# A change to a kernel

A Trainium2 kernel in raw Bass. Each change is traced through the code before it is run; then its result is given, and at the end why.

## The inputs

From the reference program:

~~~python
D_MODEL = 1024
BATCH = 1
SEQ = 256
DEPTH = 2
N_MIXERS = 2
N_META = 16
GDN_HEADS = 8
GDN_HEAD_DIM = 128
GDN_WIDTH = GDN_HEADS * GDN_HEAD_DIM
GDN_CONV = 4
CHUNK = 64
META_PAD = (-N_META) % CHUNK
SC_WIDTH = D_MODEL
SC_CONV = 3
D_FF = 2816
FFN_CONV = 3
N_LAYERS_A = (DEPTH + 1) // 2
N_LAYERS_B = DEPTH // 2
ALPHA = (2.0 * DEPTH) ** 0.25
BETA_INIT = (8.0 * DEPTH) ** -0.25
LN_EPS = 1e-5
RMS_EPS = 1e-6
L2_EPS = 1e-6
DEPTH_2 = 1
FOURIER_GROUPS = 4
FOURIER_WIDTH = D_MODEL // 2
FOURIER_GROUP_DIM = FOURIER_WIDTH // FOURIER_GROUPS
MLA_HEADS = 8
QK_NOPE_DIM = 64
QK_ROPE_DIM = 32
V_HEAD_DIM = (D_MODEL // 2) // MLA_HEADS
Q_LORA_RANK = 384
KV_LORA_RANK = 256
Q_BLOCK = 128
ROPE_THETA = 10000.0
NORM_EPS = 1e-6
N_ADA = 9
W_IN_COLS = FOURIER_WIDTH + Q_LORA_RANK + KV_LORA_RANK + QK_ROPE_DIM + 2 * D_MODEL
SPLIT_1 = FOURIER_WIDTH
SPLIT_2 = SPLIT_1 + Q_LORA_RANK
SPLIT_3 = SPLIT_2 + KV_LORA_RANK
SPLIT_4 = SPLIT_3 + QK_ROPE_DIM
_drawn_inputs = setup_inputs
def setup_inputs(seed=0):
    out = dict(first_inputs(seed))
    for name, value in second_inputs(seed + 1).items():
        if name != "x":
            out[name + "_2"] = value
    return out
def setup_inputs(seed=0):
    import zlib
    import numpy as np
    out = dict(_drawn_inputs(seed))
    spreads = {}
    factors = {'a_norm': 8.0,
     'ada_b_2': 4.644,
     'ffn1_norm_2': 8.0,
     'mix_norm_2': 8.0,
     'q_norm_2': 8.0,
     'w_q_up_2': 8.0,
     'kv_norm_2': 8.0,
     'w_kv_up_2': 4.573,
     'w_mla_out_2': 4.599,
     'ffn2_norm_2': 64.0,
     'final_norm_2': 8.847}
    for name, (base, spread) in spreads.items():
        noise = np.random.default_rng([zlib.crc32(name.encode()), seed]).standard_normal(out[name].shape)
        drawn = base * np.exp(spread * noise) if base else spread * noise
        out[name] = __import__('jax').numpy.asarray(drawn.astype(out[name].dtype))
    for name, factor in factors.items():
        out[name] = (out[name] * factor).astype(out[name].dtype)
    return out
~~~

## The kernel

This version passes the check below. Parts that the changes do not touch are left out, as marked.

~~~python
from contextlib import ExitStack
import numpy as np
import concourse.bass as bass
from concourse import mybir
F32 = mybir.dt.float32
F32R = mybir.dt.float32r
I32 = mybir.dt.int32
ALU = mybir.AluOpType
ACT = mybir.ActivationFunctionType
AX = mybir.AxisListType
P = 128
D = 1024
KT = D // P
SEQ = 256
META = 16
TOK = SEQ + META
D_FF = 2816
FT = D_FF // P
HEADS = 8
# ... lines 20 to 23 left out
LN_EPS, RMS_EPS, L2_EPS, NORM_EPS = 1e-5, 1e-6, 1e-6, 1e-6
SM_SCALE = 96 ** -0.5
# ... lines 26 to 32 left out
SLOTS = 4
# ... lines 34 to 38 left out
        self.name, self.first, self.units, self.blocks = name, first, units, blocks
def plan():
    first, out = 0, []
    for name, units, blocks in [
        ("a_in", 32, KT), ("a_out", 8, KT), ("up0", 2 * FT, KT), ("down0", 16, SLOT_BLOCKS),
        ("b_cx", 16, KT), ("b_gate", 8, KT), ("b_out", 8, KT), ("up1", 2 * FT, KT), ("down1", 16, SLOT_BLOCKS),
        ("up2", 2 * FT, KT), ("down2", 16, SLOT_BLOCKS), ("mix", 48, KT),
        ("up3", 2 * FT, KT), ("down3", 16, SLOT_BLOCKS),
    ]:
        out.append(Phase(name, first, units, blocks))
        first += units
    return out
PHASES = plan()
PH = {p.name: p for p in PHASES}
UNITS = PHASES[-1].first + PHASES[-1].units
BLOCKS_AFTER = {p.name: q.blocks for p, q in zip(PHASES, PHASES[1:])}
ADA_OPS = 9 * KT
# ... lines 56 to 61 stand in the diff
RHS_AT = {"x": 0, "gdn": 8, "ln0": 16, "ln1": 24, "ln2": 32, "rms0": 40, "rms1": 48, "rms2": 56}
C_IDENT, C_MEAN, C_ONES, C_CAUSAL, C_CAUSAL_META, C_SAME_META, C_LEVEL = range(7)
C_PAIR = C_LEVEL
N_CONST = C_LEVEL + LEVELS
_at = 0
def _place(n):
# ... lines 68 to 70 left out
V_ACONV = _place(24 * 4)
# ... lines 72 to 86 left out
def build(nc, io):
    ctx = ExitStack()
    with ctx:
        sem = lambda name: ctx.enter_context(nc.semaphore(name))
        base = (nc.sbuf_base + 63) // 32 * 32
        spot = [base]
        def at(name, shape, dt, offset):
            return nc.alloc_sbuf_tensor_at(name, shape, dt, offset=offset)
# ... lines 95 to 101 left out
        hf = new("hf", [P, KT, TOK])
        xb_at = spot[0]
        xb = new("xb", [P, KT, TOK])
        hhi = new("hhi", [P, KT, TOK], F32R)
        hlo_at = spot[0]
        hlo = new("hlo", [P, KT, TOK], F32R)
        sqb = at("sqb", [P, KT, TOK], F32, hlo_at)
        arena = spot[0]
        ahi = new("ahi", [P, FT, N_F0], F32R)
        alo = new("alo", [P, FT, N_F0], F32R)
        acc = new("acc", [P, 9, D])
        ring_at = spot[0]
        ring = new("ring", [P, 2, D])
        tb = new("tb", [P, 2, TOK])
        ab = new("ab", [P, 2, TOK])
        sb = new("sb", [P, 2, TOK])
        cm = new("cm", [P, N_CONST, P])
        vec = new("vec", [P, N_VEC])
        small = new("small", [P, 512])
# ... lines 121 to 123 left out
        spot[0] = arena
# ... lines 125 to 141 left out
        spot[0] = arena
# ... lines 143 to 149 left out
        qt = new("qt", [P, HEADS, SEQ])
        kt_ = new("kt", [P, HEADS, SEQ])
        vt = new("vt", [P, 2, 512])
        pf = new("pf", [P, 2, 4, SEQ])
        rot = at("rot", [P, HEADS, SEQ], F32, ring_at)
# ... lines 155 to 161 stand in the diff
        pr = at("pr", [P, 2, 2, SEQ], F32, ring_at)
        pt = at("pt", [P, 2, 2, SEQ], F32, ring_at + 4 * SEQ * 4)
        outb = at("outb", [P, KT, SEQ], F32, arena)
        cs = at("cs", [P, 2, SEQ], F32, small_end)
        pos = at("pos", [P, SEQ], I32, small_end)
        ps = [ctx.enter_context(nc.psum_tensor(f"ps{i}", [P, 512], F32)) for i in range(8)]
        raw_loaded = [sem(f"raw_loaded{s}") for s in range(SLOTS)]
        hi_split = sem("hi_split")
        lo_split = sem("lo_split")
        unit_done = sem("unit_done")
        tiles_read = sem("tiles_read")
        ld_x, ld_small, ld_cm, ld_ada = sem("ld_x"), sem("ld_small"), sem("ld_cm"), [sem("ld_ada0"), sem("ld_ada1")]
        ada_done = sem("ada_done")
        rhs_hi, rhs_ready = sem("rhs_hi"), sem("rhs_ready")
        a_tap, a_conv, a_act = sem("a_tap"), sem("a_conv"), sem("a_act")
        f_tap, f_conv, f_gate, hid_hi, hid_ready = sem("f_tap"), sem("f_conv"), sem("f_gate"), sem("hid_hi"), sem("hid_ready")
        mean_mm, xc_ready, sq_ready, var_mm, y_ready, hf_ready = (sem(n) for n in ("mean_mm", "xc_ready", "sq_ready", "var_mm", "y_ready", "hf_ready"))
        sum_ready, guess_ready, eps_ready = sem("sum_ready"), sem("guess_ready"), sem("eps_ready")
        dve_step, act_step = sem("dve_step"), sem("act_step")
        out_done = sem("out_done")
        sums = sb[:, 1, :]
# ... lines 183 to 186 left out
        mm_ab, ab_ready, mm_gate, g_dve, g_act, gl_ready, mm_cum = (sem(n) for n in ("mm_ab", "ab_ready", "mm_gate", "g_dve", "g_act", "gl_ready", "mm_cum"))
        sq_gdn, mm_norm, cols_ready, d_diff, d_exp, m_ready = (sem(n) for n in ("sq_gdn", "mm_norm", "cols_ready", "d_diff", "d_exp", "m_ready"))
        mm_gb, mm_cb, mm_tr, tr_read, mm_x, x_ready, mm_y, tu_ready, gu0_ready, mm_t0 = (sem(n) for n in ("mm_gb", "mm_cb", "mm_tr", "tr_read", "mm_x", "x_ready", "mm_y", "tu_ready", "gu0_ready", "mm_t0"))
        mm_v0, v0_read, vm_ready, mm_s0, mm_o0, s_ready = (sem(n) for n in ("mm_v0", "v0_read", "vm_ready", "mm_s0", "mm_o0", "s_ready"))
        mm_ks, r_ready, mm_vn, vn_ready, mm_ds, mm_o, o_read, og_ready = (sem(n) for n in ("mm_ks", "r_ready", "mm_vn", "vn_ready", "mm_ds", "mm_o", "o_read", "og_ready"))
# ... lines 192 to 198 stand in the diff
        def wide(x):
            return x[:].rearrange("p a n -> p (a n)")[:, 0:2 * SEQ]
        def col(i):
            return vec[:, bass.ds(i, 1)]
        def eps_of(eps):
            c = 316 + (eps == RMS_EPS)
            return small[:, c:c + 1]
        def ln_shift(i):
# ... lines 207 to 212 stand in the diff
            return lambda m: small[:, 3 * KT * i + m:3 * KT * i + m + 1]
        def blocks_at(kind, b0, n):
            at_ = kind * MB * P + b0 * P
            return kvq[:, at_:at_ + n * P] if b0 < MB else kvqm[:, kind * P:(kind + 1) * P]
        def S_(i):
            return small[:, i * NBLK:(i + 1) * NBLK]
        def split_hi(act, t, s, blocks):
            if not blocks:
                return
            act.wait_ge(raw_loaded[s], t * 16 + 16)
            if not isinstance(t, int) or t:
                act.wait_ge(unit_done, t * SLOTS + (s + 1 - SLOTS))
            nc.scalar.activation(whi[:, s, 0:blocks * P], raw[:, s, 0:blocks * P], ACT.Copy).then_inc(hi_split, 1)
        def split_lo(dve, t, s, blocks):
            if not blocks:
                return
            dve.wait_ge(hi_split, t * SLOTS + (s + 1))
            nc.vector.tensor_tensor(wlo[:, s, 0:blocks * P], raw[:, s, 0:blocks * P],
                                    whi[:, s, 0:blocks * P], ALU.subtract).then_inc(lo_split, 1)
        def steps(eng, phase, body):
            t0, n = phase.first // SLOTS, phase.units // SLOTS
            after = BLOCKS_AFTER.get(phase.name, 0)
            whole = n if after == phase.blocks else n - 1
            with eng.Fori(0, whole) as i:
                body(i + t0, i, phase.blocks)
            if whole < n:
                body(n - 1 + t0, n - 1, after)
# ... lines 240 to 252 left out
        def _(sp):
            sp.dma_start(vec[:], io["vec"]).then_inc(ld_small, 16)
            sp.dma_start(pos[64:96, :], io["pos"]).then_inc(ld_small, 16)
            sp.dma_start(wab[:], io["w_ab"]).then_inc(ld_small, 16)
            for k in range(KT):
                sp.dma_start(hf[:, k, :], io["x"][:, k, :]).then_inc(ld_x, 16)
            def load(p, t, i):
                for s in range(SLOTS):
                    if not isinstance(t, int) or t:
                        sp.wait_ge(lo_split, t * SLOTS + (s + 1 - SLOTS))
                    sp.dma_start(raw[:, s, 0:p.blocks * P], io["w_" + p.name][i * SLOTS + s]).then_inc(raw_loaded[s], 16)
            for p in PHASES:
                t0, n = p.first // SLOTS, p.units // SLOTS
                begin = 0
                if p.first == 0:
                    load(p, 0, 0)
                    sp.dma_start(cm[:], io["cm"]).then_inc(ld_cm, 16)
                    begin = 1
# ... lines 271 to 277 stand in the diff
        def _(pool):
            pool.wait_ge(tiles_read, 4 + PH["up0"].first)
            nc.gpsimd.memset(acc[:], 0.0).then_inc(ada_done, 1)
            for o in range(2):
                pool.dma_start(ring[:, o, :], io["ada_w"][o]).then_inc(ld_ada[o], 16)
            with pool.Fori(1, ADA_OPS // 2) as i:
# ... lines 284 to 286 left out
            pool.wait_ge(tiles_read, SLOTS + PH["mix"].first)
            pool.dma_start(dft[:], io["dft"]).then_inc(ld_dft, 16)
        @block.scalar
        def _(act):
            mine = Steps(act, act_step)
            def rhs_round(version, k, src, n):
                nc.scalar.activation(hhi[:, k, 0:n], src, ACT.Copy).then_inc(rhs_hi, 1)
            act.wait_ge(ang_ready, 1)
            nc.scalar.activation(cs[64:96, 1, :], tb[64:96, 1, 0:SEQ], ACT.Sin)
            nc.scalar.activation(cs[64:96, 0, :], ab[64:96, 1, 0:SEQ], ACT.Sin).then_inc(cs_ready, 1)
# ... lines 297 to 305 left out
            def a_kvq(i, before=True):
                for s in range(SLOTS):
# ... lines 308 to 311 left out
                    nc.scalar.activation(tb[:, s % 2, :], ps[s][:, 0:TOK], ACT.Copy,
                                         scale=col(u * 4 + (V_ACONV + 3))).then_inc(a_tap, 1)
# ... lines 314 to 351 left out
            for g, (b0, n) in enumerate(GROUPS):
                for kind, (dst, scales) in enumerate([(lambda b: ktm[:, b, :], 15), (lambda b: blocks_at(2, b, 1), 2)]):
                    act.wait_ge(mm_tr, 2 * g + kind + 1)
                    for j in range(n):
                        last = nc.scalar.activation(dst(b0 + j), ps[2 * (g % 2) + kind][:, j * P:(j + 1) * P], ACT.Copy,
                                                    scale=S_(scales)[:, b0 + j:b0 + j + 1])
# ... lines 358 to 392 left out
            def act_splits(phase):
                def body(t, i, blocks):
                    for s in range(SLOTS):
                        split_hi(act, t + 1, s, blocks)
                steps(act, phase, body)
            def act_hidden(name, n, taps=None):
                def body(t, i, blocks):
                    for p in range(2):
                        s0, s1 = 2 * p, 2 * p + 1
                        j = i * 2 + p
                        act.wait_ge(unit_done, t * SLOTS + (s0 + 1))
                        if taps is not None:
                            c = j + CONV_AT[name]
                            nc.scalar.activation(tb[:, p, 0:n], ps[s0][:, 0:n], ACT.Copy, scale=col(j * 3 + taps)).then_inc(f_tap, 1)
                            split_hi(act, t + 1, s0, blocks)
                            act.wait_ge(f_conv, c * 2 + 2)
                            nc.scalar.activation(sb[:, p, 0:n], tb[:, p, 0:n], ACT.Silu).then_inc(f_gate, 1)
                        else:
                            nc.scalar.activation(sb[:, p, 0:n], ps[s0][:, 0:n], ACT.Silu).then_inc(f_gate, 1)
                            split_hi(act, t + 1, s0, blocks)
                        split_hi(act, t + 1, s1, blocks)
                        act.wait_ge(tiles_read, t * SLOTS + (SLOTS + s0 + 2))
                        nc.scalar.activation(ahi[:, j, 0:n], ab[:, p, 0:n], ACT.Copy).then_inc(hid_hi, 1)
                steps(act, PH[name], body)
            def act_square(m, n, src):
                nc.scalar.activation(sqb[:, m, 0:n], src[:, m, 0:n], ACT.Square).then_inc(sq_ready, 1)
            def act_norm(i, n, eps, shift, version=None, src=None, ready=None):
                mine(nc.scalar.activation(small[:, 314:315], eps_of(eps), ACT.Ln))
                if src is not None:
                    for m in range(KT):
                        ready(m)
                        act_square(m, n, src)
                act.wait_ge(var_mm, i + 1)
                mine(nc.scalar.activation(tb[:, 0, 0:n], ps[5][:, 0:n], ACT.Ln, bias=eps_of(eps)))
                mine.after()
# ... lines 428 to 447 stand in the diff
                        for k in range(2):
                            split_hi(act, t + 1, s + k, blocks)
                        m = j * 2 + s // 2
                        act.wait_ge(tiles_read, t * SLOTS + (SLOTS + s + 2))
                        nc.scalar.activation(sqb[:, m, 0:SEQ], hf[:, m, 0:SEQ], ACT.Square).then_inc(sq_ready, 1)
                steps(act, PH[name], body)
            act.wait_ge(eps_ready, 1)
            nc.scalar.activation(small[:, 300:308], vec[:, V_C:V_C + KT], ACT.Silu).then_inc(c_ready, 1)
            act_splits(PH["a_out"])
# ... lines 457 to 460 left out
            def b_cx(t, i, blocks):
                for p in range(2):
                    act.wait_ge(unit_done, t * SLOTS + (2 * p + 1))
                    act.wait_ge(tiles_read, t * SLOTS + (2 * p + SLOTS))
                    nc.scalar.activation(tb[:, p, 0:N_F0], ps[2 * p][:, 0:N_F0], ACT.Copy).then_inc(f_tap, 1)
                    split_hi(act, t + 1, 2 * p, blocks)
                    split_hi(act, t + 1, 2 * p + 1, blocks)
            def b_gate(t, i, blocks):
                for s in range(SLOTS):
                    split_hi(act, t + 1, s, blocks)
                    act.wait_ge(tiles_read, t * SLOTS + (SLOTS + s + 1))
                    nc.scalar.activation(ahi[:, i * SLOTS + s, 0:N_B], ab[:, s % 2, 0:N_B], ACT.Copy).then_inc(hid_hi, 1)
            steps(act, PH["b_cx"], b_cx)
            steps(act, PH["b_gate"], b_gate)
            act_splits(PH["b_out"])
            act_ln(2, N_B, "ln2")
            act_hidden("up1", N_F1, V_FCONV + FT * 3)
            act_splits(PH["down1"])
            act_ln(3, N_F1)
            MIX = PH["mix"]
            M0 = MIX.first // SLOTS
            def mix_splits(u, k=1):
# ... lines 483 to 490 stand in the diff
                act.wait_ge(unit_done, MIX.first + u + 1)
                b_ = ps[u % SLOTS]
                if u == 0:
                    nc.scalar.activation(krot[64:96, :], b_[64:96, 0:SEQ], ACT.Copy).then_inc(tiles_read, 1)
                elif u < X_UF:
                    nc.scalar.activation(lat[:, u - X_LAT, :], b_[:, 0:SEQ], ACT.Copy).then_inc(tiles_read, 1)
                    act.wait_ge(tiles_read, SLOTS + MIX.first + u + 1)
                    nc.scalar.activation(lsq[:, u - X_LAT, :], lat[:, u - X_LAT, :], ACT.Square).then_inc(ls_sq, 1)
                else:
                    nc.scalar.activation(uf[:, u - X_UF, :], b_[:, 0:SEQ], ACT.Copy).then_inc(tiles_read, 1)
                mix_splits(u)
                if u == X_GA - 2:
                    act.wait_ge(lat_v, 1)
                    nc.scalar.activation(wide(ab), wide(tb), ACT.Abs_reciprocal_sqrt).then_inc(lat_guess, 1)
            for j in range(5):
                act.wait_ge(lat_y, j + 1)
                nc.scalar.activation(lhi[:, j, :], lat[:, j, :], ACT.Copy, scale=col(V_QN + j)).then_inc(lat_hi, 1)
# ... lines 508 to 541 left out
            for h in range(HEADS + 2):
                if h < HEADS:
# ... lines 544 to 546 left out
                    for c in range(2):
                        last = nc.scalar.activation(pr[:, h % 2, c, :], ps[4 + h % 2][:, c * SEQ:(c + 1) * SEQ], ACT.Exp,
                                                    scale=SM_SCALE, bias=small[:, 112 + 2 * h + c:113 + 2 * h + c],
# ... lines 550 to 555 left out
                if 0 <= h - 1 < HEADS:
                    g = h - 1
                    act.wait_ge(t_mm, g + 1)
                    if g >= 2:
                        act.wait_ge(o_mm, g - 1)
                    nc.scalar.activation(pt[:, g % 2, :, :], ps[6 + g % 2][:, :].rearrange("p (c n) -> p c n", n=SEQ), ACT.Copy).then_inc(t_read, 1)
                if h >= 2:
                    g = h - 2
                    half = slice((g % 2) * 64, (g % 2) * 64 + 64)
                    act.wait_ge(o_mm, g + 1)
                    nc.scalar.activation(ohi[half, g // 2, :], ps[6 + g % 2][half, 0:SEQ], ACT.Copy).then_inc(o_hi, 1)
            nc.scalar.activation(gates[:, 12:16, :], gates[:, 12:16, :], ACT.Sigmoid).then_inc(gates_ready, 1)
            for u in range(X_MO, X_OUT):
                mix_splits(u)
                act.wait_ge(tiles_read, SLOTS + MIX.first + u + 1)
                m = 2 * (u - X_MO)
                nc.scalar.activation(hhi[:, m:m + 2, 0:SEQ], xb[:, m:m + 2, 0:SEQ], ACT.Copy).then_inc(y_hi, 1)
            for u in range(X_OUT, MIX.units):
# ... lines 574 to 581 stand in the diff
        def _(dve):
            mine = Steps(dve, dve_step)
            def step(instruction):
                mine(instruction)
                mine.after()
            def rsqrt(out, x, n, tmp):
                step(nc.vector.tensor_scalar(out.bitcast(I32), x.bitcast(I32), -0.5, 1597463007.0, ALU.mult, ALU.add))
# ... lines 589 to 592 left out
            def rhs_rest(version, k, src, n):
                dve.wait_ge(rhs_hi, RHS_AT[version] + k + 1)
                nc.vector.tensor_tensor(hlo[:, k, 0:n], src, hhi[:, k, 0:n], ALU.subtract).then_inc(rhs_ready, 1)
            nc.vector.memset(small[:, 0:1], 0.0).then_inc(tiles_read, SLOTS)
# ... lines 597 to 628 left out
            def conv(u, i, s):
                t_ = tb[:, s % 2, :]
# ... lines 631 to 789 left out
            def dve_residual(name, n, off):
                phase = PH[name]
# ... lines 792 to 795 left out
                def body(t, i, blocks, last=False):
                    for s in range(0, SLOTS, per):
                        m = i * (SLOTS // per) + s // per
                        dve.wait_ge(unit_done, t * SLOTS + (s + per))
                        nc.vector.scalar_tensor_tensor(xb[:, m, 0:n], hf[:, m, off:off + n], ALPHA, ps[s][:, 0:n],
                                                       ALU.mult, ALU.add).then_inc(tiles_read, per)
                        dve.wait_ge(tiles_read, t * SLOTS + (SLOTS + s + per))
                        nc.vector.tensor_tensor(sums[:, 0:n], sums[:, 0:n], xb[:, m, 0:n], ALU.add).then_inc(sum_ready, 1)
                        if not last or s < SLOTS - per:
                            rest(t, i, s, blocks)
                            if name in ADA_AT:
                                for j in range(2):
                                    dve_ada(i * 4 + (ADA_AT[name] + s + j), j)
# ... lines 809 to 814 left out
            def dve_hidden(name, n, taps=None):
                def body(t, i, blocks):
                    for p in range(2):
                        s0, s1 = 2 * p, 2 * p + 1
                        j = i * 2 + p
                        if taps is not None:
                            c = j + CONV_AT[name]
                            dve.wait_ge(f_tap, c + 1)
                            nc.vector.scalar_tensor_tensor(tb[:, p, 0:n], ps[s0][:, 1:n + 1], col(j * 3 + (taps + 1)),
                                                           tb[:, p, 0:n], ALU.mult, ALU.add).then_inc(f_conv, 1)
                            dve.wait_ge(f_conv, c * 2 + 1)
                            nc.vector.scalar_tensor_tensor(tb[:, p, 0:n], ps[s0][:, 2:n + 2], col(j * 3 + (taps + 2)),
                                                           tb[:, p, 0:n], ALU.mult, ALU.add).then_inc(f_conv, 1)
                        split_lo(dve, t + 1, s0, blocks)
                        dve.wait_ge(f_gate, j + (GATE_AT[name] + 1))
                        dve.wait_ge(unit_done, t * SLOTS + (s1 + 1))
                        off = 0 if taps is None else 2
                        nc.vector.tensor_tensor(ab[:, p, 0:n], sb[:, p, 0:n], ps[s1][:, off:off + n], ALU.mult).then_inc(tiles_read, 2)
                        if name in ADA_AT:
                            dve_ada(i * 2 + (ADA_AT[name] + p), p)
                        dve.wait_ge(hid_hi, j + (HID_AT[name] + 1))
                        nc.vector.tensor_tensor(alo[:, j, 0:n], ab[:, p, 0:n], ahi[:, j, 0:n], ALU.subtract).then_inc(hid_ready, 1)
                        split_lo(dve, t + 1, s1, blocks)
                steps(dve, PH[name], body)
            def dve_norm(i, n, src, eps, gain, shift, version=None, dst=None, meanwhile=None):
                if i < 4:
                    dve.wait_ge(mean_mm, i + 1)
                    for m in range(KT):
                        nc.vector.tensor_tensor(xb[:, m, 0:n], xb[:, m, 0:n], ps[4][:, 0:n], ALU.subtract).then_inc(xc_ready, 1)
                if meanwhile:
                    meanwhile()
                dve.wait_ge(guess_ready, i + 1)
                v_, y_, t_ = tb[:, 0, 0:n], ab[:, 0, 0:n], sb[:, 0, 0:n]
                step(nc.vector.tensor_tensor(t_, y_, y_, ALU.mult))
                step(nc.vector.scalar_tensor_tensor(v_, ps[5][:, 0:n], eps, t_, ALU.add, ALU.mult))
                step(nc.vector.scalar_tensor_tensor(y_, v_, 3.0, y_, ALU.subtract, ALU.mult))
                dst = xb if dst is None else dst
                for m in range(KT):
                    nc.vector.scalar_tensor_tensor(dst[:, m, 0:n], src[:, m, 0:n], gain(m), y_, ALU.mult, ALU.mult).then_inc(y_ready, 1)
                if version:
                    for m in range(KT):
                        dve.wait_ge(rhs_hi, RHS_AT[version] + m + 1)
                        nc.vector.scalar_tensor_tensor(hlo[:, m, 0:n], xb[:, m, 0:n], shift(m), hhi[:, m, 0:n],
                                                       ALU.add, ALU.subtract).then_inc(rhs_ready, 1)
# ... lines 859 to 892 left out
            def b_gate(t, i, blocks):
                for s in range(SLOTS):
# ... lines 895 to 901 left out
                    nc.vector.tensor_tensor(alo[:, m, 0:N_B], ab[:, s % 2, 0:N_B], ahi[:, m, 0:N_B], ALU.subtract).then_inc(hid_ready, 1)
            steps(dve, PH["b_cx"], b_cx)
            dve.wait_ge(tiles_read, SLOTS + PH["b_gate"].first)
# ... lines 905 to 912 left out
            def mix_splits(u, k=1):
                for v in range(u, u + k):
                    nxt = v + SLOTS
                    split_lo(dve, M0 + nxt // SLOTS, nxt % SLOTS, KT)
            step(nc.vector.memset(sums[:, 0:SEQ], 0.0))
            dve.wait_ge(mods_mm, 3)
            step(nc.vector.tensor_tensor(small[:, 0:72], ps[6][:, 0:72], vec[:, V_ADAB:V_ADAB + 72], ALU.add))
# ... lines 920 to 926 stand in the diff
                    mine(last)
            last.then_inc(mods_ready, 1)
            dve.wait_ge(mods_ready, 1)
            def gated_residual(t, i, blocks, per, gate, squares=None):
                for s in range(0, SLOTS, per):
                    m = i * (SLOTS // per) + s // per
                    dve.wait_ge(unit_done, t * SLOTS + (s + per))
                    nc.vector.scalar_tensor_tensor(hf[:, m, 0:SEQ], ps[s][:, 0:SEQ], small[:, bass.ds(m + gate * KT, 1)],
                                                   hf[:, m, 0:SEQ], ALU.mult, ALU.add).then_inc(tiles_read, per)
                    for j in range(per):
                        split_lo(dve, t + 1, s + j, blocks)
                    if squares is not None:
                        add_squares(squares, m)
# ... lines 940 to 953 stand in the diff
            dve.wait_ge(lat_mm, 1)
            for f0, f1, at_ in ((0, 3, 0), (3, 5, SEQ)):
                last = nc.vector.tensor_scalar(wide(tb)[:, at_:at_ + SEQ], ps[4][:, at_:at_ + SEQ], 1.0 / ((f1 - f0) * P), NORM_EPS, ALU.mult, ALU.add)
            last.then_inc(lat_v, 1)
            mix_splits(X_UF + 2)
            dve.wait_ge(lat_guess, 1)
            step(nc.vector.tensor_tensor(wide(sb), wide(ab), wide(ab), ALU.mult))
            step(nc.vector.tensor_tensor(wide(tb), wide(tb), wide(sb), ALU.mult))
            step(nc.vector.scalar_tensor_tensor(wide(ab), wide(tb), 3.0, wide(ab), ALU.subtract, ALU.mult))
            for j in range(5):
                at_ = 0 if j < 3 else SEQ
                nc.vector.tensor_tensor(lat[:, j, :], lat[:, j, :], wide(ab)[:, at_:at_ + SEQ], ALU.mult).then_inc(lat_y, 1)
            mix_splits(X_UF + 3)
            for j in range(5):
                dve.wait_ge(lat_hi, j + 1)
                nc.vector.scalar_tensor_tensor(llo[:, j, :], lat[:, j, :], col(V_QN + j), lhi[:, j, :], ALU.mult, ALU.subtract).then_inc(lat_ready, 1)
# ... lines 970 to 1003 left out
            for h in range(HEADS + 2):
# ... lines 1005 to 1025 left out
                if h >= 2:
                    g = h - 2
                    half = slice((g % 2) * 64, (g % 2) * 64 + 64)
                    dve.wait_ge(o_hi, g + 1)
                    nc.vector.tensor_tensor(olo[half, g // 2, :], ps[6 + g % 2][half, 0:SEQ], ohi[half, g // 2, :], ALU.subtract).then_inc(o_ready, 1)
            dve.wait_ge(gates_ready, 1)
            for u in range(X_MO, X_OUT + 1):
                if u < X_OUT:
                    dve.wait_ge(unit_done, MIX.first + u + 1)
                    m = 2 * (u - X_MO)
                    t_ = gates[:, 8 + m:10 + m, :]
                    step(nc.vector.tensor_tensor(t_, t_, ps[u % SLOTS][:, :].rearrange("p (g n) -> p g n", n=SEQ), ALU.mult))
                    nc.vector.tensor_tensor(xb[:, m:m + 2, 0:SEQ], xb[:, m:m + 2, 0:SEQ], t_, ALU.add).then_inc(tiles_read, 1)
                    mix_splits(u)
                if u > X_MO:
                    m = 2 * (u - 1 - X_MO)
                    dve.wait_ge(y_hi, u - X_MO)
                    nc.vector.tensor_tensor(hlo[:, m:m + 2, 0:SEQ], xb[:, m:m + 2, 0:SEQ], hhi[:, m:m + 2, 0:SEQ], ALU.subtract).then_inc(y_lo, 1)
# ... lines 1044 to 1051 stand in the diff
        def _(pe):
            def unit(t, s, blocks, n, rhi, rlo, out=None, first=True, last=True, k0=0, k_wait=None):
                pe.wait_ge(lo_split, t * SLOTS + (s + 1))
                if first:
                    pe.wait_ge(tiles_read, t * SLOTS + (s + 1))
                out = ps[s][:, 0:n] if out is None else out
                for k in range(blocks):
                    if k_wait is not None:
# ... lines 1060 to 1064 left out
                ins.then_inc(unit_done, 1)
            def first_step(t, n, version):
                for s in range(2):
                    pe.wait_ge(lo_split, t * SLOTS + s + 1)
                    pe.wait_ge(tiles_read, t * SLOTS + s + 1)
                    for k in range(KT):
                        if s == 0:
                            pe.wait_ge(rhs_hi, RHS_AT[version] + k + 1)
                        w = slice(k * P, (k + 1) * P)
                        nc.tensor.matmul(ps[s][:, 0:n], whi[:, s, w], hhi[:, k, 0:n], start=k == 0, stop=False)
                        nc.tensor.matmul(ps[s][:, 0:n], wlo[:, s, w], hhi[:, k, 0:n], start=False, stop=False)
                for s in range(2):
                    for k in range(KT):
                        if s == 0:
                            pe.wait_ge(rhs_ready, RHS_AT[version] + k + 1)
                        ins = nc.tensor.matmul(ps[s][:, 0:n], whi[:, s, k * P:(k + 1) * P], hlo[:, k, 0:n], start=False, stop=k == KT - 1)
# ... lines 1081 to 1090 stand in the diff
            def one(u):
                a_unit(u // SLOTS, u % SLOTS)
            def a_unit(t, s):
                unit(t, s, KT, TOK, lambda k: hhi[:, k, 0:TOK], lambda k: hlo[:, k, 0:TOK])
            pe.wait_ge(ld_small, 48)
            pe.wait_ge(ld_x, 16 * KT)
            for k in range(KT):
                last = nc.tensor.matmul(ps[7][0:2 * HEADS, 0:TOK], wab[:, k, :], hf[:, k, :], start=k == 0, stop=k == KT - 1)
# ... lines 1099 to 1258 left out
            def pe_norm(i, n):
                if i < 4:
                    pe.wait_ge(sum_ready, SUMS_AT[i] + KT)
                    nc.tensor.matmul(ps[4][:, 0:n], cm[:, C_MEAN, :], sums[:, 0:n], start=True, stop=True).then_inc(mean_mm, 1)
                if i >= 4:
                    pe.wait_ge(sum_ready, SUMS_AT[i] + KT)
                    nc.tensor.matmul(ps[5][:, 0:n], cm[:, C_MEAN, :], sums[:, 0:n], start=True, stop=True).then_inc(var_mm, 1)
                    return
                for m in range(KT):
                    pe.wait_ge(sq_ready, i * KT + m + 1)
                    last = nc.tensor.matmul(ps[5][:, 0:n], cm[:, C_MEAN, :], sqb[:, m, 0:n], start=m == 0, stop=m == KT - 1)
                last.then_inc(var_mm, 1)
# ... lines 1271 to 1279 left out
            with pe.Fori(t0, t0 + 2) as t:
                for s in range(SLOTS):
                    unit(t, s, KT, N_B, lambda k: ahi[:, k, 0:N_B], lambda k: alo[:, k, 0:N_B],
                         k_wait=None if s else lambda k: pe.wait_ge(hid_ready, HID_AT["b_gate"] + k + 1))
            pe_norm(2, N_B)
            mods(3, 4, 5)
            stream(PH["up1"], N_B, "ln2")
            down("down1", N_F1)
            pe_norm(3, N_F1)
# ... lines 1289 to 1296 stand in the diff
                def k_wait(k):
                    if version:
                        pe.wait_ge(rhs_ready, RHS_AT[version] + k + 1)
                    elif k % 2 == 0:
                        pe.wait_ge(y_lo, k // 2 + 1)
                unit(M0 + u // SLOTS, u % SLOTS, KT, SEQ, lambda k: hhi[:, k, 0:SEQ], lambda k: hlo[:, k, 0:SEQ],
# ... lines 1303 to 1385 left out
            for h in range(HEADS + 2):
# ... lines 1387 to 1399 left out
                if 0 <= h - 1 < HEADS:
                    g = h - 1
                    pe.wait_ge(p_ready, g + 1)
                    if g >= 2:
                        pe.wait_ge(o_ready, g - 1)
# ... lines 1405 to 1407 left out
                    last.then_inc(t_mm, 1)
                if h >= 2:
                    g = h - 2
                    pe.wait_ge(t_read, g + 1)
                    half = (g % 2) * 64
                    for kc in range(2):
                        last = nc.tensor.matmul(ps[6 + g % 2][half:half + 64, 0:SEQ], vt[:, kc, g * 64:(g + 1) * 64], pt[:, g % 2, kc, :], start=kc == 0, stop=kc == 1)
                    last.then_inc(o_mm, 1)
            pe.wait_ge(o_ready, HEADS)
            for u in range(X_MO, X_OUT):
# ... lines 1418 to 1425 stand in the diff
    i, j = np.arange(P)[:, None], np.arange(P)[None, :]
    same = i // META == j // META
    out = [i == j, np.full((P, P), 1.0 / D), np.ones((P, P)), i <= j, same & (i <= j), same]
    out.append(-1.0 * ((i >> 1 == j >> 1) & (i < j)))
    for l in range(1, LEVELS):
# ... lines 1431 to 1471 left out
    for at_, v_ in ((V_ALOG, a["a_log"][0]), (V_DT, a["a_dt_bias"][0])):
# ... lines 1473 to 1532 left out
~~~

## The check

Each version is built for the chip and then run in the instruction-level simulator with its race detector on. The run must end, and the outputs must be finite and agree with the reference within bounds. A version can fail by a data race, a semaphore race, a deadlock, NaN or inf, wrong values, a read of memory that it has not written, or a refusal by the build. The simulator fills memory that was never written with NaN and refuses most reads of bytes that still belong to an earlier tile.

## Change 1, to the kernel above

~~~diff
--- before.py
+++ after.py
@@ -56,6 +56,9 @@
 ADA_AT = {"up0": 0, "down0": FT, "b_cx": FT + 16, "b_gate": FT + 24, "up1": FT + 28}
 CONV_AT = {"up0": 0, "b_cx": FT, "up1": FT + KT}
 GATE_AT = {"up0": 0, "up1": FT, "up2": 2 * FT, "up3": 3 * FT}
+LATE_AT = {"up2": 0, "up3": FT}
+Y_AT = {0: 0, 1: KT, 2: 2 * KT, 3: 3 * KT, 5: 4 * KT, 7: 5 * KT}
+N_SH = SEQ + 2
 HID_AT = {"up0": 0, "b_gate": FT, "up1": FT + KT, "up2": 2 * FT + KT, "up3": 3 * FT + KT}
 SUMS_AT = {i: i * KT for i in range(8)}
 X_LAT, X_UF, X_GA, X_Q, X_K, X_V, X_GB, X_GC, X_FO, X_MO, X_OUT = 1, 6, 10, 14, 17, 19, 20, 28, 32, 36, 40
@@ -155,7 +158,8 @@
         lsq = at("lsq", [P, 5, SEQ], F32, spot[0])
         fhi = new("fhi", [P, 4, SEQ], F32R)
         flo = new("flo", [P, 4, SEQ], F32R)
-        assert spot[0] <= ring_at, (spot[0], ring_at)
+        assert spot[0] <= ring_at - SEQ * 4, (spot[0], ring_at)
+        rt = at("rt", [P, SEQ], F32, ring_at - SEQ * 4)
         spot[0] = arena + SEQ * 4
         ohi = new("ohi", [P, 4, SEQ], F32R)
         olo = new("olo", [P, 4, SEQ], F32R)
@@ -192,7 +196,7 @@
         mods_mm, mods_ready, ls_sq, lat_mm, lat_y, lat_hi, lat_ready = (sem(n) for n in ("mods_mm", "mods_ready", "ls_sq", "lat_mm", "lat_y", "lat_hi", "lat_ready"))
         four1, pf_ready, four2, f_hi, f_ready = (sem(n) for n in ("four1", "pf_ready", "four2", "f_hi", "f_ready"))
         q_mm, q_read, k_mm, k_read, v_mm, v_read = (sem(n) for n in ("q_mm", "q_read", "k_mm", "k_read", "v_mm", "v_read"))
-        rope_ready, s_mm, m_ready2, p_exp, p_ready, t_mm, t_read, o_mm, o_hi, o_ready, gates_ready, lat_v, lat_guess = (sem(n) for n in ("rope_ready", "s_mm", "m_ready2", "p_exp", "p_ready", "t_mm", "t_read", "o_mm", "o_hi", "o_ready", "gates_ready", "lat_v", "lat_guess"))
+        rope_ready, s_mm, m_ready2, p_exp, p_ready, t_mm, t_read, o_mm, o_hi, o_ready, gates_ready, lat_v, lat_guess, late_g, late_u = (sem(n) for n in ("rope_ready", "s_mm", "m_ready2", "p_exp", "p_ready", "t_mm", "t_read", "o_mm", "o_hi", "o_ready", "gates_ready", "lat_v", "lat_guess", "late_g", "late_u"))
         ld_dft, ang_ready, cs_ready, y_hi, y_lo = (sem(n) for n in ("ld_dft", "ang_ready", "cs_ready", "y_hi", "y_lo"))
         c_ready, b_tap = sem("c_ready"), sem("b_tap")
         ogb = at("ogb", [P, HEADS, N_A], F32, arena)
@@ -207,6 +211,8 @@
             return lambda m: col(V_LN + (2 * i + 1) * KT + m)
         def ln_gain(i):
             return lambda m: col(V_LN + 2 * i * KT + m)
+        def shifts(i):
+            return small[:, 3 * KT * i:3 * KT * i + KT].unsqueeze(2).to_broadcast([P, KT, 2])
         def a_of(i):
             return lambda m: small[:, 72 + KT * i + m:73 + KT * i + m]
         def sh_of(i):
@@ -271,7 +277,7 @@
                 with sp.Fori(begin, n) as i:
                     load(p, i + t0, i)
             for m in range(KT):
-                sp.wait_ge(y_ready, 7 * KT + m + 1)
+                sp.wait_ge(y_ready, Y_AT[7] + m + 1)
                 sp.dma_start(io["out"][:, m, :], outb[:, m, :]).then_inc(out_done, 16)
             sp.wait_ge(out_done, 16 * KT)
         @block.gpsimd
@@ -428,20 +434,37 @@
                 nc.scalar.activation(ab[:, 0, 0:n], tb[:, 0, 0:n], ACT.Exp, scale=-0.5).then_inc(guess_ready, 1)
                 if version:
                     for m in range(KT):
-                        act.wait_ge(y_ready, i * KT + m + 1)
+                        act.wait_ge(y_ready, Y_AT[i] + m + 1)
                         nc.scalar.activation(hhi[:, m, 0:n], xb[:, m, 0:n], ACT.Identity, bias=shift(m)).then_inc(rhs_hi, 1)
                 if i < 4:
                     for m in range(KT):
-                        act.wait_ge(y_ready, i * KT + m + 1)
+                        act.wait_ge(y_ready, Y_AT[i] + m + 1)
                         nc.scalar.activation(hf[:, m, 0:n], xb[:, m, 0:n], ACT.Identity, bias=shift(m)).then_inc(hf_ready, 1)
-                        if i == 3 and m:
-                            act.wait_ge(hf_ready, i * KT + m)
-                            act_square(m - 1, n, hf)
-                if i == 3:
-                    act.wait_ge(hf_ready, 4 * KT)
-                    act_square(KT - 1, n, hf)
             def act_ln(i, n, version=None):
                 act_norm(i, n, LN_EPS, ln_shift(i), version, xb, lambda m: act.wait_ge(xc_ready, i * KT + m + 1))
+            def act_late_norm(i, which, version, ready, squares=None):
+                mine(nc.scalar.activation(small[:, 314:315], eps_of(RMS_EPS), ACT.Abs_reciprocal_sqrt))
+                ready()
+                nc.scalar.activation(hhi[:, :, SEQ:N_SH], shifts(which), ACT.Copy)
+                for m in range(KT):
+                    nc.scalar.activation(hhi[:, m, 0:SEQ], hf[:, m, 0:SEQ], ACT.Copy, scale=a_of(which)(m)).then_inc(rhs_hi, 1)
+                if squares is not None:
+                    for m in range(KT):
+                        nc.scalar.activation(squares[:, m, 0:SEQ], hf[:, m, 0:SEQ], ACT.Square).then_inc(sq_ready, 1)
+                act.wait_ge(var_mm, i + 1)
+                nc.scalar.activation(ab[:, 0, 0:SEQ], ps[5][:, 0:SEQ], ACT.Abs_reciprocal_sqrt, bias=eps_of(RMS_EPS)).then_inc(guess_ready, 1)
+            def act_hidden_late(name):
+                def body(t, i, blocks):
+                    for p in range(2):
+                        s0, s1 = 2 * p, 2 * p + 1
+                        j = i * 2 + p
+                        split_hi(act, t + 1, s0, blocks)
+                        act.wait_ge(late_g, j + (LATE_AT[name] + 1))
+                        nc.scalar.activation(sb[:, p, 0:SEQ], tb[:, p, 0:SEQ], ACT.Silu, bias=small[:, 302 + p:303 + p]).then_inc(f_gate, 1)
+                        split_hi(act, t + 1, s1, blocks)
+                        act.wait_ge(tiles_read, t * SLOTS + (SLOTS + s0 + 2))
+                        nc.scalar.activation(ahi[:, j, 0:SEQ], ab[:, p, 0:SEQ], ACT.Copy).then_inc(hid_hi, 1)
+                steps(act, PH[name], body)
             def act_down_squares(name, i):
                 def body(t, j, blocks):
                     for s in range(0, SLOTS, 2):
@@ -483,8 +506,11 @@
                 for v in range(u, u + k):
                     nxt = v + SLOTS
                     split_hi(act, M0 + nxt // SLOTS, nxt % SLOTS, KT)
-            act_norm(4, SEQ, RMS_EPS, sh_of(0), "rms0")
-            act_hidden("up2", SEQ)
+            def mods_there():
+                act.wait_ge(mods_ready, 1)
+                act.wait_ge(hf_ready, 4 * KT)
+            act_late_norm(4, 0, "rms0", mods_there, squares=xb)
+            act_hidden_late("up2")
             act_down_squares("down2", 5)
             act_norm(5, SEQ, RMS_EPS, sh_of(1), "rms1")
             for u in range(X_GA):
@@ -574,8 +600,8 @@
                 mix_splits(u)
                 act.wait_ge(tiles_read, SLOTS + MIX.first + u + 1)
                 nc.scalar.activation(qt[:, u - X_OUT, :], hf[:, u - X_OUT, 0:SEQ], ACT.Square).then_inc(sq_ready, 1)
-            act_norm(6, SEQ, RMS_EPS, sh_of(2), "rms2")
-            act_hidden("up3", SEQ)
+            act_late_norm(6, 2, "rms2", lambda: act.wait_ge(tiles_read, SLOTS + PH["up3"].first))
+            act_hidden_late("up3")
             act_down_squares("down3", 7)
             act_norm(7, SEQ, RMS_EPS, None)
         @block.vector
@@ -920,7 +946,7 @@
             for i in range(3):
                 step(nc.vector.scalar_tensor_tensor(small[:, 72 + KT * i:80 + KT * i], small[:, (3 * i + 1) * KT:(3 * i + 2) * KT], 1.0,
                                                     vec[:, V_NORM + KT * i:V_NORM + KT * (i + 1)], ALU.add, ALU.mult))
-            step(nc.vector.tensor_scalar(small[:, 72:72 + 3 * KT], small[:, 72:72 + 3 * KT], -0.5, None, ALU.mult))
+            mine(nc.vector.tensor_scalar(small[:, 72 + KT:72 + 2 * KT], small[:, 72 + KT:72 + 2 * KT], -0.5, None, ALU.mult))
             for g in (2, 8):
                 last = nc.vector.tensor_scalar(small[:, g * KT:(g + 1) * KT], small[:, g * KT:(g + 1) * KT], 0.5, None, ALU.mult)
                 if g == 2:
@@ -940,14 +966,47 @@
             def add_squares(norm, m):
                 dve.wait_ge(sq_ready, m + (norm * KT + 1))
                 dve.wait_ge(sum_ready, m + (SUMS_AT[norm]))
-                nc.vector.tensor_tensor(sums[:, 0:SEQ], sums[:, 0:SEQ], (qt if norm == 6 else sqb)[:, m, 0:SEQ], ALU.add).then_inc(sum_ready, 1)
+                nc.vector.tensor_tensor(sums[:, 0:SEQ], sums[:, 0:SEQ], {4: xb, 6: qt}.get(norm, sqb)[:, m, 0:SEQ], ALU.add).then_inc(sum_ready, 1)
             def down_squares(name, gate, norm):
                 step(nc.vector.memset(sums[:, 0:SEQ], 0.0))
                 steps(dve, PH[name], lambda t, i, blocks: gated_residual(t, i, blocks, 2, gate, norm))
-            for m in range(KT):
-                add_squares(4, m)
-            dve_norm(4, SEQ, hf, NORM_EPS, a_of(0), sh_of(0), "rms0")
-            dve_hidden("up2", SEQ)
+            def dve_late_norm(i, which, version, squares):
+                for m in range(KT):
+                    dve.wait_ge(rhs_hi, RHS_AT[version] + m + 1)
+                    if m == 0:
+                        nc.vector.tensor_tensor(hlo[:, :, SEQ:N_SH], shifts(which), hhi[:, :, SEQ:N_SH], ALU.subtract)
+                    nc.vector.scalar_tensor_tensor(hlo[:, m, 0:SEQ], hf[:, m, 0:SEQ], a_of(which)(m), hhi[:, m, 0:SEQ],
+                                                   ALU.mult, ALU.subtract).then_inc(rhs_ready, 1)
+                if squares:
+                    for m in range(KT):
+                        add_squares(i, m)
+                dve.wait_ge(guess_ready, i + 1)
+                v_, y_, t_ = tb[:, 0, 0:SEQ], ab[:, 0, 0:SEQ], sb[:, 0, 0:SEQ]
+                step(nc.vector.tensor_tensor(t_, y_, y_, ALU.mult))
+                step(nc.vector.scalar_tensor_tensor(v_, ps[5][:, 0:SEQ], NORM_EPS, t_, ALU.add, ALU.mult))
+                step(nc.vector.scalar_tensor_tensor(rt[:], v_, 3.0, y_, ALU.subtract, ALU.mult))
+            def dve_hidden_late(name):
+                def body(t, i, blocks):
+                    for p in range(2):
+                        s0, s1 = 2 * p, 2 * p + 1
+                        j = i * 2 + p
+                        dve.wait_ge(unit_done, t * SLOTS + (s0 + 1))
+                        nc.vector.tensor_copy(small[:, 302 + p:303 + p], ps[s0][:, SEQ:SEQ + 1])
+                        nc.vector.scalar_tensor_tensor(tb[:, p, 0:SEQ], ps[s0][:, 0:SEQ], -0.5, rt[:], ALU.mult, ALU.mult).then_inc(late_g, 1)
+                        split_lo(dve, t + 1, s0, blocks)
+                        dve.wait_ge(unit_done, t * SLOTS + (s1 + 1))
+                        nc.vector.tensor_copy(small[:, 304 + p:305 + p], ps[s1][:, SEQ:SEQ + 1])
+                        nc.vector.scalar_tensor_tensor(ab[:, p, 0:SEQ], ps[s1][:, 0:SEQ], -0.5, rt[:], ALU.mult, ALU.mult).then_inc(late_u, 1)
+                        dve.wait_ge(f_gate, j + (GATE_AT[name] + 1))
+                        dve.wait_ge(late_u, j + (LATE_AT[name] + 1))
+                        nc.vector.scalar_tensor_tensor(ab[:, p, 0:SEQ], ab[:, p, 0:SEQ], small[:, 304 + p:305 + p], sb[:, p, 0:SEQ],
+                                                       ALU.add, ALU.mult).then_inc(tiles_read, 2)
+                        split_lo(dve, t + 1, s1, blocks)
+                        dve.wait_ge(hid_hi, j + (HID_AT[name] + 1))
+                        nc.vector.tensor_tensor(alo[:, j, 0:SEQ], ab[:, p, 0:SEQ], ahi[:, j, 0:SEQ], ALU.subtract).then_inc(hid_ready, 1)
+                steps(dve, PH[name], body)
+            dve_late_norm(4, 0, "rms0", squares=True)
+            dve_hidden_late("up2")
             down_squares("down2", 2, 5)
             dve_norm(5, SEQ, hf, NORM_EPS, a_of(1), sh_of(1), "rms1")
             mix_splits(0, X_UF + 2)
@@ -1044,8 +1103,8 @@
             step(nc.vector.memset(sums[:, 0:SEQ], 0.0))
             for i in range(2):
                 gated_residual(M0 + X_OUT // SLOTS + i, i, KT, 1, 5, squares=6)
-            dve_norm(6, SEQ, hf, NORM_EPS, a_of(2), sh_of(2), "rms2")
-            dve_hidden("up3", SEQ)
+            dve_late_norm(6, 2, "rms2", squares=False)
+            dve_hidden_late("up3")
             down_squares("down3", 8, 7)
             dve_norm(7, SEQ, hf, NORM_EPS, lambda m: col(V_NORM + 3 * KT + m), None, dst=outb)
         @block.tensor
@@ -1081,10 +1140,12 @@
                     ins.then_inc(unit_done, 1)
                 for s in range(2, SLOTS):
                     unit(t, s, KT, n, lambda k: hhi[:, k, 0:n], lambda k: hlo[:, k, 0:n])
-            def stream(phase, n, version=None):
+            def stream(phase, n, version=None, norm=None):
                 t0 = phase.first // SLOTS
                 if version:
                     first_step(t0, n, version)
+                if norm:
+                    pe_norm(norm, SEQ)
                 with pe.Fori(t0 + (1 if version else 0), t0 + phase.units // SLOTS) as t:
                     for s in range(SLOTS):
                         unit(t, s, KT, n, lambda k: hhi[:, k, 0:n], lambda k: hlo[:, k, 0:n])
@@ -1289,8 +1350,7 @@
             mods(6, 7, 8)
             MIX = PH["mix"]
             M0 = MIX.first // SLOTS
-            pe_norm(4, SEQ)
-            stream(PH["up2"], SEQ, "rms0")
+            stream(PH["up2"], N_SH, "rms0", norm=4)
             down("down2", SEQ)
             pe_norm(5, SEQ)
             def mix_tile(u, version):
@@ -1418,8 +1478,7 @@
                 mix_blocks(u, out_place(u, ohi, olo), lambda: pe.wait_ge(tiles_read, MIX.first + u + 1))
             for u in range(X_OUT, MIX.units):
                 mix_tile(u, None)
-            pe_norm(6, SEQ)
-            stream(PH["up3"], SEQ, "rms2")
+            stream(PH["up3"], N_SH, "rms2", norm=6)
             down("down3", SEQ)
             pe_norm(7, SEQ)
 def constants():
~~~

### Trace

1. The hunks, in order.
- Constants: `LATE_AT`, `Y_AT`, and `N_SH` = 258.
- Memory: `rt`, 1024 bytes per partition just below `ring_at`, with a tighter assert.
- Semaphores: `late_g` and `late_u`.
- `shifts(i)`: `small[:, 24i:24i+8]` broadcast to [P, 8, 2].
- SP waits `Y_AT[7]+m+1`.
- ACT: norm-3 squares of `hf` are removed. `act_late_norm` writes `hhi`, its columns 256:258, `xb` squares and `ab`. `act_hidden_late` uses `tb`, `sb`, `ab`, `ahi` and `small[:, 302+p]`. Norms 4 and 6 move to these.
- DVE: -0.5 now scales only `small[:, 80:88]`, under `mine`. `dve_late_norm` and `dve_hidden_late` are new.
- PE: `stream` runs `pe_norm` (bank 5) after `first_step`, with n = 258.

2. Arithmetic. The old path normalised before the product. The new one forms W·(a·hf) in columns 0:256 and W·shift in column 256. `rt` is `(v-3)*y` with v = (x+eps)·y², which is -2r. The product `ps * -0.5 * rt` is therefore r·W·(a·hf). Silu adds column 256 as bias, and the up half adds `small[:, 304+p]`. This requires a without the old -0.5: slices 0 and 2 are now unscaled and feed the late norms. Slice 1, 72+8 to 72+16, keeps -0.5 for `dve_norm(5)`. The signs agree.

3. Does replacing `step` by `mine` on `small[:, 80:88]` expose a read? The three producers are still `step`, so the input has landed. The next instructions touch columns 16:24 and 64:72. The later `mods_ready` increment follows on the same VectorE FIFO, and `dve.wait_ge(mods_ready, 1)` precedes any use. ACT reads a only after `mods_there`.

4. `y_ready` counts: norms 0 to 3 give 32, norm 5 gives 33 to 40, and norm 7 gives 41 to 48. `Y_AT[5]` = 32 and `Y_AT[7]` = 40 match. `sq_ready`: norms 0 to 3 end at 32, the new `xb` squares give 33 to 40, down2 gives 41 to 48, and the `qt` squares 49 to 56. `add_squares(4, m)` waits m+33, so the removed norm-3 squares are exactly replaced. `sum_ready` starts from 32 and reaches 40 for `pe_norm(4)`.

5. Removed waits. The old squares waited on `hf_ready`; `mods_there` waits `hf_ready` 32, the total of four norms. Is `xb` safe as the squares' target? ACT itself read `xb` to make `hf`, after `y_ready`; DVE's subtractions and gains precede that. DVE reads the squares after `sq_ready`, and norm 5 writes `xb` again later on DVE. `sqb` would have been wrong here because it shares bytes with `hlo`, which DVE now fills at the same time; `{4: xb, 6: qt}` avoids that.

6. `hhi` and `hlo`. The earlier PE reads of `hhi` (up1) end before `var_mm` 4, which ACT has waited on. For up3, `tiles_read` ≥ SLOTS + up3.first means all MIX units were evacuated. `hlo` carries the norm-3 squares until `var_mm` 4; DVE writes it only after `rhs_hi` 41, later on ACT. Columns 256:258 lie within TOK = 272. ACT writes the `hhi` tail before its first `rhs_hi`, and DVE writes the `hlo` tail before its first `rhs_ready`. Neither tail write has its own increment; both ride on a later completion of the same engine, which the Trainium skill describes as a strict FIFO for ScalarE and VectorE. PE waits on these for k = 0.

7. A deadlock from moving `pe_norm`? `first_step` needs `rhs_hi` 41 to 48, `rhs_ready` 41 to 48, already split weights and `tiles_read`. ACT emits all `rhs_hi` before squares and before `var_mm`. DVE emits all `rhs_ready` before `add_squares` and `guess_ready`. PE finishes `first_step`'s four units, then waits `sum_ready` 40, which needs only ACT squares and DVE additions. Then come `var_mm` 5, `guess_ready` 5, `rt`, and the hidden loop. The weights of step t0+1 are split inside that loop, after `pe_norm`, so no cycle forms. Norm 6 has its sums ready from `gated_residual`, which needs none of up3.

8. Bank 5. The matmul writes `ps[5]`, ACT reads it after `var_mm`, and DVE reads it after `guess_ready`. The stream uses banks 0 to 3 only. 258 fp32 values are 1032 bytes, inside a 2 KiB bank.

9. Hidden loop, j = 0, p = 0: DVE waits `unit_done`, copies column 256 to `small[:, 302]`, writes `tb[:, 0]` and raises `late_g` to 1. ACT waits `late_g` 1, reads both, and raises `f_gate` to 2·22+1 = 45. DVE fills `small[:, 304]` and `ab[:, 0]`, raises `late_u` to 1, waits `f_gate` 45 and `late_u` 1, multiplies, and adds 2 to `tiles_read`. The wait on `late_u` covers the same-engine scalar-operand hazard that the Trainium skill warns of. ACT rounds `ahi` after `tiles_read`, and DVE subtracts after `hid_hi`.

10. Middle, j = 2: rewriting `small[:, 302]` and `tb[:, 0]` follows DVE's wait on `f_gate` for j = 0. Rewriting `ab[:, 0]` follows its wait on `hid_hi` for j = 0. ACT's new `sb[:, 0]` follows `late_g` 3, after the product of j = 0, which was also covered by `tiles_read`. Last trip j = 21: `late_g` and `late_u` reach 22, where up3 begins with `LATE_AT` 22. Order within a trip: split_hi s0, Silu, split_hi s1 on ACT against split_lo s0, product, split_lo s1 on DVE; every wait has an earlier producer.

11. `sums` is `sb[:, 1]`. Could Silu at p = 1 overwrite it before PE reads? ACT has waited `var_mm` in the late norm. The scratch `sb[:, 0]` and `tb[:, 0]` are finished under `step`. The dropped ACT `unit_done` wait guarded a PSUM read ACT no longer makes.

12. `rt` overlays the end of `acc`, row 8. PE's last use of `acc` precedes `mods_mm` 3, awaited by DVE; `ahi` and `alo` lie lower. `small[:, 302:306]` lies in the old Silu of c; `ADA_AT["up1"]` + 22 = 72 ends the ada operations in up1. Other uses of those columns, the name `rt` in left-out lines and the total behind the assert are not visible.

13. Operand rules: each `scalar_tensor_tensor` has one PSUM tensor; writes go to SBUF fp32 or F32R; `Copy` with a per-partition scale already occurs in the code. The step-0 broadcast is a free-dimension input.

14. No fault follows from the printed lines. The riskiest new access is ACT's bias read of `small[:, 302+p]`, closed by `late_g` and, for reuse, by DVE's `f_gate` wait. The residual risk is the unseen space total and unseen names. The forecast is a pass.

Verdict before the run: it passes the check (chance of passing: 82 in 100).

### Result

The version passed the check.

## Why change 1 passed

A near version deadlocked:

~~~text
DeadlockException: Deadlock detected!
simulate(): machine quiescent with 58 timeline(s) still parked — deadlock:
  core 0 I-10943: parked on SemWait { wait: SyncWait { sync_type: semaphore, id: 96, ant_name: Some("barrier_Pool_Activation_PE_DVE_SP_gather"), wait_mode: sem_ge_imm, wait_value: Some(4), wait_reg: None }, receive_overhead_ns: 8 }
  core 0 I-11001: parked on SemWait { wait: SyncWait { sync_type: semaphore, id: 105, ant_name: Some("lo_split"), wait_mode: sem_ge_reg, wait_value: None, wait_reg: Some("SP_tmp_669") }, receive_overhead_ns: 0 }
[cut]
~~~

From that version to this one:

~~~diff
--- before.py
+++ after.py
@@ -58,4 +58,5 @@
 GATE_AT = {"up0": 0, "up1": FT, "up2": 2 * FT, "up3": 3 * FT}
 LATE_AT = {"up2": 0, "up3": FT}
+Y_AT = {0: 0, 1: KT, 2: 2 * KT, 3: 3 * KT, 5: 4 * KT, 7: 5 * KT}
 N_SH = SEQ + 2
 HID_AT = {"up0": 0, "b_gate": FT, "up1": FT + KT, "up2": 2 * FT + KT, "up3": 3 * FT + KT}
@@ -277,5 +278,5 @@
                     load(p, i + t0, i)
             for m in range(KT):
-                sp.wait_ge(y_ready, 7 * KT + m + 1)
+                sp.wait_ge(y_ready, Y_AT[7] + m + 1)
                 sp.dma_start(io["out"][:, m, :], outb[:, m, :]).then_inc(out_done, 16)
             sp.wait_ge(out_done, 16 * KT)
@@ -434,9 +435,9 @@
                 if version:
                     for m in range(KT):
-                        act.wait_ge(y_ready, i * KT + m + 1)
+                        act.wait_ge(y_ready, Y_AT[i] + m + 1)
                         nc.scalar.activation(hhi[:, m, 0:n], xb[:, m, 0:n], ACT.Identity, bias=shift(m)).then_inc(rhs_hi, 1)
                 if i < 4:
                     for m in range(KT):
-                        act.wait_ge(y_ready, i * KT + m + 1)
+                        act.wait_ge(y_ready, Y_AT[i] + m + 1)
                         nc.scalar.activation(hf[:, m, 0:n], xb[:, m, 0:n], ACT.Identity, bias=shift(m)).then_inc(hf_ready, 1)
             def act_ln(i, n, version=None):
~~~

The easiest place to break was the `y_ready` count. `dve_norm` increments it eight times per call, but norms 4 and 6 now use `dve_late_norm`, which never does. Norms 0 to 3 bring it to 32, norm 5 to 40 and norm 7 to 48. `Y_AT = {0: 0, 1: KT, 2: 2 * KT, 3: 3 * KT, 5: 4 * KT, 7: 5 * KT}` gives exactly those starts, so `act.wait_ge(y_ready, Y_AT[i] + m + 1)` asks for 33 at norm 5 and SP asks for 41 to 48 at the end.

The near version kept `i * KT + m + 1`: at norm 5 ACT asks for 41 while DVE has supplied only 40, and DVE's next step waits for ACT's `rhs_hi`. ACT then issues no further `split_hi`, DVE no `split_lo`, and SP's load parks. The message shows that end, SP parked on `lo_split`; ACT's own park is likely in the cut part. The final SP wait, 57 against at most 48, would also have hung. The rule comes from the code: a cumulative wait must count only increments that still occur.

The other moved counts close too: `sq_ready` and `sum_ready` both reach 40 before norm 4's matmul, and `late_g` and `late_u` reach 22 where `LATE_AT["up3"]` starts.

On a chip. No chip run of this version is shown, and a pass in the simulator leaves that open.

The trace in hindsight. The forecast was right. Step 4 decided it: it recounted `y_ready` as 33 to 40 and 41 to 48 and matched both bases, the very count the near version got wrong. Step 7 closed the moved `pe_norm`. Step 14 nevertheless named the bias read of `small[:, 302+p]` as the riskiest access.

Step 13 is false: "each `scalar_tensor_tensor` has one PSUM tensor". Of the six new ones three read PSUM (`v_`, `tb`, the first `ab`); the `hlo`, `rt` and second `ab` ones read none. At most one each is the true count.

Step 12 rested partly on left-out lines, the last use of `acc` and the other uses of `small[:, 302:306]`. The pass settles the assert and the unseen names, and it settles these overlaps for the simulator only.

To carry over. When a stage stops incrementing a cumulative semaphore, recount the base of every later wait on it, on every engine, including the last output DMA's wait.
